# A change to a kernel

A Trainium2 kernel in raw Bass. Each change is traced through the code before it is run; then its result is given, and at the end why.

## The inputs

From the reference program:

~~~python
D_MODEL = 2048
BATCH = 1
SEQ = 256
DEPTH = 2
CHUNK = 64
N_MIXERS = 2
N_LAYERS_A = (DEPTH + 1) // 2
N_LAYERS_B = DEPTH // 2
FOX_HEADS = 16
FOX_HEAD_DIM = D_MODEL // FOX_HEADS
FOX_QKV = FOX_HEADS * FOX_HEAD_DIM
FOX_IN = 3 * FOX_QKV + FOX_HEADS
FOX_Q_BLOCK = 128
FOX_FORGET_BIAS = 3.0
SWA_Q_HEADS = 32
SWA_KV_HEADS = 4
SWA_HEAD_DIM = D_MODEL // SWA_Q_HEADS
SWA_Q = SWA_Q_HEADS * SWA_HEAD_DIM
SWA_KV = SWA_KV_HEADS * SWA_HEAD_DIM
SWA_IN = SWA_Q + 2 * SWA_KV
SWA_WINDOW = 128
SWA_WIN_CHUNKS = SWA_WINDOW // CHUNK
ROPE_THETA = 10000.0
D_FF = 11 * D_MODEL // 4
CONV_WIDTH = 3
EPS = 1e-6
kernel_name = "fox_swa_sink_convglu_hybrid"
_drawn_inputs = setup_inputs
def setup_inputs(seed: int = 0) -> dict:
    key = jax.random.key(seed)
    ks = jax.random.split(key, 17)
    def normal(k, shape, scale):
        return jax.random.normal(k, shape, jnp.float32) * scale
    out_scale = (2 * DEPTH) ** -0.5
    return {
        "x": normal(ks[0], (BATCH, SEQ, D_MODEL), 1.0),
        "attn_norm": 1.0 + normal(ks[1], (DEPTH, D_MODEL), 0.1),
        "ffn_norm": 1.0 + normal(ks[2], (DEPTH, D_MODEL), 0.1),
        "fox_w_in": normal(ks[3], (N_LAYERS_A, D_MODEL, FOX_IN), D_MODEL ** -0.5),
        "fox_f_bias": FOX_FORGET_BIAS + normal(ks[4], (N_LAYERS_A, FOX_HEADS), 0.5),
        "fox_q_norm": 1.0 + normal(ks[5], (N_LAYERS_A, FOX_HEAD_DIM), 0.1),
        "fox_k_norm": 1.0 + normal(ks[6], (N_LAYERS_A, FOX_HEAD_DIM), 0.1),
        "fox_w_out": normal(ks[7], (N_LAYERS_A, FOX_QKV, D_MODEL), FOX_QKV ** -0.5 * out_scale),
        "swa_w_in": normal(ks[8], (N_LAYERS_B, D_MODEL, SWA_IN), D_MODEL ** -0.5),
        "swa_q_norm": 1.0 + normal(ks[9], (N_LAYERS_B, SWA_HEAD_DIM), 0.1),
        "swa_k_norm": 1.0 + normal(ks[10], (N_LAYERS_B, SWA_HEAD_DIM), 0.1),
        "swa_sinks": normal(ks[11], (N_LAYERS_B, SWA_Q_HEADS), 0.5),
        "swa_w_out": normal(ks[12], (N_LAYERS_B, SWA_Q, D_MODEL), SWA_Q ** -0.5 * out_scale),
        "ffn_w_up": normal(ks[13], (DEPTH, D_MODEL, 2 * D_FF), D_MODEL ** -0.5),
        "ffn_conv_w": normal(ks[14], (DEPTH, CONV_WIDTH, D_FF), CONV_WIDTH ** -0.5),
        "ffn_conv_b": normal(ks[15], (DEPTH, D_FF), 0.02),
        "ffn_w_down": normal(ks[16], (DEPTH, D_FF, D_MODEL), D_FF ** -0.5 * out_scale),
    }
def setup_inputs(seed=0):
    import zlib
    import numpy as np
    out = dict(_drawn_inputs(seed))
    spreads = {}
    factors = {'fox_q_norm': 3.259,
     'fox_k_norm': 3.726,
     'swa_q_norm': 7.133,
     'swa_k_norm': 7.045,
     'swa_sinks': 8.0,
     'ffn_conv_b': 6.973}
    for name, (base, spread) in spreads.items():
        noise = np.random.default_rng([zlib.crc32(name.encode()), seed]).standard_normal(out[name].shape)
        drawn = base * np.exp(spread * noise) if base else spread * noise
        out[name] = __import__('jax').numpy.asarray(drawn.astype(out[name].dtype))
    for name, factor in factors.items():
        out[name] = (out[name] * factor).astype(out[name].dtype)
    return out
~~~

## The kernel

This version passes the check below. Parts that the changes do not touch are left out, as marked.

~~~python
from contextlib import ExitStack
import numpy as np
import concourse.bass as bass
from concourse import mybir
F32 = mybir.dt.float32
F32R = mybir.dt.float32r
ACT = mybir.ActivationFunctionType
ALU = mybir.AluOpType
AX_X = mybir.AxisListType.X
P = 128
D = 2048
T = 256
TT = T // P
KT = D // P
FF = 11 * D // 4
FT = FF // P
LAYERS = 2
EPS = 1e-6
FOX_H, FOX_D = 16, 128
FOX_PAIRS = FOX_H // 2
SWA_H, SWA_KV, SWA_D = 32, 4, 64
SWA_GROUPS = SWA_H // 4
CHUNK = 64
NEG = -1e30
RAW = 4
UNIT = 1024
GROUP4 = 8
DOWN_UNITS = FT // 2
UP_GROUPS = FF // 512
U_F = 0
U_FOX = U_F + 2
U_FOX_OUT = U_FOX + 12 * FOX_PAIRS
U_FFN = [U_FOX_OUT + 32, 0]
U_SWA = U_FFN[0] + 2 * GROUP4 * UP_GROUPS + 4 * DOWN_UNITS
U_SWA_OUT = U_SWA + 8 + 4 * SWA_GROUPS
U_FFN[1] = U_SWA_OUT + 32
U_END = U_FFN[1] + 2 * GROUP4 * UP_GROUPS + 4 * DOWN_UNITS
def constant_table():
    i = np.arange(P)
    parts = {}
# ... lines 41 to 45 left out
    half = SWA_D // 2
    src = np.where(i % SWA_D < half, i + half, i - half)
    parts["swap"] = (i[:, None] == src[None, :]).astype(np.float64)
    inv = np.float32(10000.0) ** (-np.arange(half, dtype=np.float32) / np.float32(half))
# ... lines 50 to 61 stand in the diff
        cols += a.shape[1]
    return np.concatenate([a.astype(np.float32) for a in parts.values()], axis=1), at
def trunk(nc, x, attn_norm, ffn_norm, fox_w_in, fox_f_bias, fox_q_norm, fox_k_norm, fox_w_out,
          swa_w_in, swa_q_norm, swa_k_norm, swa_sinks, swa_w_out, ffn_w_up, ffn_conv_w,
          ffn_conv_b, ffn_w_down, out):
    table, col = constant_table()
    consts = nc.inline_tensor(table, name="const_table").ap()
    with ExitStack() as ctx:
        def sem(name):
            return ctx.enter_context(nc.semaphore(name))
        place = [nc.sbuf_base + (-nc.sbuf_base) % 64]
        def sb(name, shape, dt=F32, at=None):
            size = int(np.prod(shape[1:])) * 4
            size += -size % 32
            if at is None:
                at = place[0]
                place[0] += size
            assert at + size <= nc.sbuf_usable_end, (name, at + size)
            return nc.alloc_sbuf_tensor_at(name, shape, dt, offset=at)
# ... lines 81 to 85 left out
        ident = sb("ident", [P, P])
# ... lines 87 to 92 left out
        rcol = sb("rcol", [P, TT])
# ... lines 94 to 99 left out
        ybuf = sb("ybuf", [P, 4, T])
        region = place[0]
# ... lines 102 to 107 stand in the diff
            inr[0] += size
            assert inr[0] <= region + FT * 2 * T * 4
            return sb(name, shape, dt, at=inr[0] - size)
        oT = rg("oT", [P, KT, 2, T], F32R)
        qs = rg("qs", [P, 2, T])
        sq = rg("sq", [P, 2, T])
# ... lines 114 to 134 stand in the diff
        fe = rg("fe", [P, T])
        fm = rg("fm", [P, T])
# ... lines 137 to 150 stand in the diff
        w_land = [sem(f"w_land{s}") for s in range(RAW)]
        x_land = [sem(f"x_land{q}") for q in range(4)]
        i_land = sem("i_land")
        c_land = sem("c_land")
        f_land = sem("f_land")
        s_land = sem("s_land")
# ... lines 157 to 159 left out
        unit_done = sem("unit_done")
        v_set = sem("v_set")
# ... lines 162 to 164 left out
        v_x = sem("v_x")
# ... lines 166 to 178 left out
        v_c = sem("v_c")
        a_cst = sem("a_cst")
        v_gain = sem("v_gain")
        a_half = sem("a_half")
        v_q1 = sem("v_q1")
# ... lines 184 to 187 left out
        a_rk = sem("a_rk")
        v_qn = sem("v_qn")
# ... lines 190 to 202 stand in the diff
        p_pv = sem("p_pv")
        v_on = sem("v_on")
        p_ot = sem("p_ot")
        a_oh = sem("a_oh")
        v_ol = sem("v_ol")
# ... lines 208 to 256 left out
        FOX_N = 2 * FOX_PAIRS
        def swa_plan():
            steps = [("unit", U_SWA + j, "k", 0, j) for j in range(3)] + [("stats", 2)]
# ... lines 260 to 282 stand in the diff
        def out_plan(base):
            if base == U_FOX_OUT:
# ... lines 285 to 293 stand in the diff
            if u < U_FOX:
                return 6
# ... lines 296 to 304 left out
        def norm_last(n):
            if n < FOX_N:
                return U_FOX + 12 * (n // 2) + 4 * (n % 2) + 3
            return U_SWA + 3 if n == FOX_N else U_SWA + 8 + 4 * (n - FOX_N - 1) + 3
        def norm_bank(n):
# ... lines 310 to 323 stand in the diff
            return (xT[:, :, :].rearrange("p (i g q) t -> p i g q t", i=2, g=2)[:, i, g, q, :],
                    gains[:, GAIN[2], :].rearrange(split, i=2, g=2)[:, i, g, q:q + 1],
                    hs[:, :, :, :].rearrange("p (i g q) h t -> p i g q h t", i=2, g=2)[:, i, g, q, :, :])
        X_LOAD, X_OUT0, X_DOWN0, X_OUT1, X_DOWN1 = (8 * n for n in range(5))
        block = ctx.enter_context(nc.Block())
        @block.sync
        def _(sp):
# ... lines 331 to 342 left out
            cs = lambda name: consts[:, col[name][0]:col[name][1]]
            for p in range(FOX_PAIRS):
                for j in range(12):
                    u = U_FOX + 12 * p + j
                    if u == RAW:
                        for dst, src in ((mean_d[:, :], cs("mean_d")), (mean_h[:, :], cs("mean_fox")),
                                         (mask[:, 0:P], cs("causal")),
                                         (qg0[:, :], fox_q_norm[0].rearrange("(p a) -> p a", a=1)),
                                         (kg[:, :], fox_k_norm[0].rearrange("(p a) -> p a", a=1))):
# ... lines 352 to 357 stand in the diff
            def ffn_loads(layer):
                base = U_FFN[layer]
                with sp.Fori(0, UP_GROUPS) as i:
                    for j in range(16):
                        w = ffn_w_up[layer].rearrange("(k p) (h g c) -> p k h g c", p=P, h=2, c=512)
                        k0 = 2 * (j % 8)
                        load(base + 16 * i + j, w[:, k0:k0 + 2, j // 8, i, :], (base + j) % RAW)
                base += 16 * UP_GROUPS
                with sp.Fori(0, 2) as i:
                    for j in range(2 * DOWN_UNITS):
                        w = ffn_w_down[layer].rearrange("(k p) (i g c) -> p k i g c", p=P, i=2, c=512)
                        k0 = 2 * (j % DOWN_UNITS)
# ... lines 370 to 389 stand in the diff
                load(U_SWA_OUT + n, rows(swa_w_out[0], 4 * (n % 4), 4, 256 * (n // 4), 256), (U_SWA_OUT + n) % RAW)
            ffn_loads(1)
            for n in range(8):
                q, t = n // 2, n % 2
                sp.wait_ge(a_out if t else v_out, q + 1)
                sp.dma_start(out[0, t * P:(t + 1) * P, 512 * q:512 * q + 512],
                             xin[:, t, 512 * q:512 * q + 512]).then_inc(o_land, 16)
            sp.wait_ge(o_land, 8 * 16)
        @block.scalar
        def _(act):
# ... lines 400 to 434 left out
            def step(s):
# ... lines 436 to 457 left out
                elif kind == "evac":
                    b = norm_bank(n)
                    act.wait_ge(unit_done, norm_last(n) + 1)
                    if n > 0:
                        act.wait_ge(v_qn, n)
                    act.activation(qs[:, :, :], ps[:, b:b + 2, 0:T], ACT.Copy).then_inc(a_half, 1)
                elif kind == "sq":
                    act.wait_ge(v_qs, n + 1)
                    act.activation(sq[:, :, :], qs[:, :, :], ACT.Square).then_inc(a_sq, 1)
# ... lines 467 to 478 stand in the diff
                    act.wait_ge(a_ln, n + 1)
                    act.activation(rb[:, :, :], lnb[:, :, :], ACT.Exp, scale=-0.5).then_inc(a_rk, 1)
                elif kind == "evac_v":
                    act.wait_ge(unit_done, v_last(n) + 1)
                    if n >= 2:
# ... lines 484 to 493 stand in the diff
                        act.wait_ge(p_pt, n - 3)
# ... lines 495 to 510 stand in the diff
                        act.wait_ge(p_pv, n - 3)
# ... lines 512 to 520 stand in the diff
                    for j in range(16):
                        conv_hi_loop(base + RAW, 16, i, j)
# ... lines 523 to 525 left out
                        if j == 7:
                            act.wait_ge(unit_done, 16 * i + (base + 8))
# ... lines 528 to 566 left out
            for n in range(8):
                act.wait_ge(v_x, n + 1)
# ... lines 569 to 572 left out
                square_x(X_LOAD + n, n)
            for s in fox_plan() + out_plan(U_FOX_OUT):
# ... lines 575 to 590 stand in the diff
            def conv_lo(u):
                slot = u % RAW
                dve.wait_ge(hi_ready, u + 1)
                tt(wlo[slot][:, :], raw[slot][:, :], whi[slot][:, :].bitcast(F32), ALU.subtract).then_inc(lo_ready, 1)
            def conv_lo_loop(first, step_, i, j):
                u0 = first + j
                slot = u0 % RAW
# ... lines 598 to 619 left out
            def step(s):
# ... lines 621 to 656 left out
                elif kind == "evac":
                    b = norm_bank(n)
                    dve.wait_ge(a_half, n + 1)
                    tt(qs[:, :, :], qs[:, :, :], ps[:, b:b + 2, T:2 * T], ALU.add).then_inc(v_q1, 1)
                    dve.wait_ge(v_q1, n + 1)
                    dve.wait_ge(a_r, 1 if n < FOX_N else 3)
                    tt(qs[:, :, :], qs[:, :, :], rbc[:, None, :].to_broadcast([P, 2, T]), ALU.mult).then_inc(v_qs, 1)
                elif kind == "qn":
# ... lines 665 to 672 stand in the diff
                        if pair >= 2:
                            dve.wait_ge(p_s, 2 * (pair - 1))
# ... lines 675 to 681 stand in the diff
                elif kind == "rot":
                    m = n - FOX_N
                    dve.wait_ge(v_qn, n + 1)
                    if m:
                        dve.wait_ge(v_qr, m)
                    tt(t1[:, :, :], tq[:, :, :], cos[:, None, :].to_broadcast([P, 2, T]), ALU.mult)
                    dve.wait_ge(p_rot, m + 1)
                    tt(t2[:, :, :], ps[:, 7, :].rearrange("p (f t) -> p f t", f=2),
# ... lines 690 to 735 stand in the diff
                def up_group(i):
                    for j in range(16):
                        conv_lo_loop(base + RAW, 16, i, j)
                        if j == 7:
                            dve.wait_ge(a_g, i + (it0 + 1))
                            tt(gbuf[:, :, 2:T + 2], gbuf[:, :, 2:T + 2], ps[:, 0:4, T:2 * T], ALU.add).then_inc(v_gate, 1)
# ... lines 742 to 832 left out
            for n in range(3, 8):
                add_square(X_LOAD + n)
# ... lines 835 to 842 stand in the diff
            for n in range(0, 8, 2):
# ... lines 844 to 846 left out
        def _(pe):
            def mm_w(slot, kj, f, width, moving, bank, first, last):
# ... lines 849 to 851 left out
                lo = lambda: pe.matmul(ps[:, bank, 0:T], wlo[slot][:, c:c + P], moving[:, 0, :], start=False, stop=False)
# ... lines 853 to 857 left out
            def unit(s):
# ... lines 859 to 868 left out
                elif kind == "v":
                    for kj in range(4):
                        k = 4 * j + kj
                        w0 = kj * 256
                        for t in range(TT):
# ... lines 874 to 878 left out
                            last = pe.matmul(o, hs[:, k, 0, tok], whi[slot][:, w0:w0 + 256], start=False,
                                             stop=k == KT - 1 and t == TT - 1)
                else:
# ... lines 882 to 888 stand in the diff
                            src = oT if kind == "o" else hs
                            last = mm_w(slot, kj, f, 2, src[:, k, :, :], b + f, k == 0, k == KT - 1)
                last.then_inc(unit_done, 1)
            def free_bank(s):
                _, u, kind, g, j = s
# ... lines 894 to 905 left out
                elif kind in "qkv":
                    if u < U_SWA + 4:
                        pe.wait_ge(v_x, X_DOWN0 + 6)
                    elif kind == "v":
                        pe.wait_ge(v_x, X_DOWN0 + 8)
                    else:
                        pe.wait_ge(v_q1, FOX_N + (1, 1, 2)[g] if g < 3 else FOX_N + 1 + g)
                else:
                    fox = u < U_FFN[0]
                    xb = X_OUT0 if fox else X_OUT1
                    if g == 0:
                        pe.wait_ge(v_qs, FOX_N if fox else FOX_N + 1 + SWA_GROUPS)
# ... lines 918 to 924 stand in the diff
            bank7 = [(v_tab, 2)]
            def take_bank7(by):
                pe.wait_ge(*bank7[0])
                bank7[0] = by
            def step(s):
# ... lines 930 to 939 left out
                    last.then_inc(p_rc, 1)
# ... lines 941 to 953 stand in the diff
                elif kind == "PT":
                    pe.wait_ge(a_ex, n + 1)
                    if n > 0:
                        pe.wait_ge(a_pt, n)
                    for a in range(3):
# ... lines 959 to 1017 stand in the diff
                pe.wait_ge(v_ss, 8 * (n + 1))
                pe.wait_ge(f_land, 6 * 16)
                pe.matmul(ps[:, b, 0:T], mean_d[:, :], ssacc[:, 0, :], start=True, stop=False)
                pe.matmul(ps[:, b, 0:T], mean_d[:, :], ssacc[:, 1, :], start=False, stop=True).then_inc(p_ss, 1)
            def ffn(layer):
                base, it0, n0 = U_FFN[layer], UP_GROUPS * layer, KT * (2 * layer + 1)
                pe.wait_ge(v_x, (X_OUT1 if layer else X_OUT0) + 7)
# ... lines 1025 to 1105 left out
def kernel(**inputs):
# ... lines 1107 to 1110 left out
    for name in _INS:
        a = np.ascontiguousarray(inputs[name])
        arrays[f"in_{name}"] = a
        args.append(nc.dram_tensor(f"in_{name}", a.shape, mybir.dt.from_np(a.dtype), kind="ExternalInput").ap())
    args.append(nc.dram_tensor("out_x", (1, T, D), F32, kind="ExternalOutput").ap())
# ... lines 1116 to 1118 left out
~~~

## The check

Each version is built for the chip and then run in the instruction-level simulator with its race detector on. The run must end, and the outputs must be finite and agree with the reference within bounds. A version can fail by a data race, a semaphore race, a deadlock, NaN or inf, wrong values, a read of memory that it has not written, or a refusal by the build. The simulator fills memory that was never written with NaN and refuses most reads of bytes that still belong to an earlier tile.

## Change 1, to the kernel above

~~~diff
--- before.py
+++ after.py
@@ -50,12 +50,6 @@
     ang = np.arange(T, dtype=np.float32)[None, :] * inv.astype(np.float32)[i % half][:, None]
     parts["cos"] = np.cos(ang)
     parts["sin"] = np.sin(ang) * np.where(i % SWA_D < half, -1.0, 1.0)[:, None]
-    qc = i // CHUNK
-    k0 = np.arange(P) // CHUNK
-    k1 = (CHUNK + np.arange(P + CHUNK)) // CHUNK
-    sees = lambda q, k: np.where((k[None, :] <= q[:, None]) & (k[None, :] >= q[:, None] - 1), 0.0, NEG)
-    parts["window0"] = sees(qc, k0)
-    parts["window1"] = sees(qc + 2, k1)
     at, cols = {}, 0
     for name, a in parts.items():
         at[name] = (cols, cols + a.shape[1])
@@ -102,6 +96,7 @@
         xin = sb("xin", [P, TT, D], at=region)
         gs = sb("gs", [P, UP_GROUPS, 4, 2, T], F32R, at=region)
         inr = [region]
+        place[0] = region + FT * 2 * T * 4
         def rg(name, shape, dt=F32):
             size = int(np.prod(shape[1:])) * 4
             size += -size % 32
@@ -114,21 +109,15 @@
         lnb = rg("lnb", [P, 2, T])
         rb = rg("rb", [P, 2, T])
         qn = rg("qn", [P, 2, 2, T])
+        own = inr[0]
         kn = rg("kn", [P, 2, 2, T])
-        tq = rg("tq", [P, 2, T])
-        t1 = rg("t1", [P, 2, T])
-        t2 = rg("t2", [P, 2, T])
-        kdup = rg("kdup", [P, SWA_KV, T])
         vt = rg("vt", [P, 2, TT, T])
         pr = rg("pr", [P, 4, 3, P])
         pT = rg("pT", [P, 4, 3, P])
         on = rg("on", [P, 2, TT, P])
         mean_h = rg("mean_h", [P, P])
-        swap = rg("swap", [P, P])
-        cos = rg("cos", [P, T])
-        sin = rg("sin", [P, T])
-        mask = rg("mask", [P, 320])
-        mask_r = rg("mask_r", [P, 320], F32R)
+        mask = rg("mask", [P, P])
+        mask_r = rg("mask_r", [P, P], F32R)
         ident_r = rg("ident_r", [P, P], F32R)
         nc_k = rg("nc_k", [P, T])
         fz = rg("fz", [P, T])
@@ -137,14 +126,34 @@
         ones_t = rg("ones_t", [P, T])
         mx = rg("mx", [P, 4, 2])
         nm = rg("nm", [P, 4, 2])
-        es = rg("es", [P, 4, 2])
         ls = rg("ls", [P, 4, 2])
         rl = rg("rl", [P, 4, 2])
         qg = rg("qg", [P, 1])
         kg = rg("kg", [P, 1])
         qg0 = rg("qg0", [P, 1])
         fb = rg("fb", [P, 1])
-        sinks = rg("sinks", [P, SWA_H])
+        inr[0] = own
+        swa_tab = rg("swa_tab", [P, 2 * P + 2 * T])
+        mean_s, swap = swa_tab[:, 0:P], swa_tab[:, P:2 * P]
+        cos, sin = swa_tab[:, 2 * P:2 * P + T], swa_tab[:, 2 * P + T:2 * P + 2 * T]
+        tq = rg("tq", [P, 2, T])
+        t1 = rg("t1", [P, 2, T])
+        t2 = rg("t2", [P, 2, T])
+        kz = rg("kz", [P, SWA_KV, 2, T])
+        vb = rg("vb", [P, 3, SWA_KV, 3 * SWA_D])
+        prs = rg("prs", [P, 4, 4, P])
+        pTs = rg("pTs", [P, 2, 4, P])
+        mxs = rg("mxs", [P, 4, 4])
+        nms = rg("nms", [P, 4, 4])
+        sds = rg("sds", [P, 4, 4])
+        ess = rg("ess", [P, 4, 4])
+        lss = rg("lss", [P, 4, 4])
+        rls = rg("rls", [P, 4, 4])
+        nsk = rg("nsk", [P, SWA_GROUPS, 2])
+        qgs = rg("qgs", [P, 1])
+        qgs0 = sb("qgs0", [P, 1])
+        kgs = sb("kgs", [P, 1])
+        sinks = sb("sinks", [P, SWA_H])
         small = sb("small", [FT, 4 * LAYERS, P], at=ybuf_at)
         grow = sb("grow", [KT, 2 * LAYERS, P], at=hf_at)
         ps = ctx.enter_context(nc.psum_tensor("ps", [P, 8, 512], F32))
@@ -190,13 +199,28 @@
         p_rot = sem("p_rot")
         v_rope = sem("v_rope")
         v_qr = sem("v_qr")
-        a_kd = sem("a_kd")
+        g_zero = sem("g_zero")
+        a_kz = sem("a_kz")
+        a_vw = sem("a_vw")
+        v_sink = sem("v_sink")
+        s_s = sem("s_s")
+        s_mx = sem("s_mx")
+        s_nm = sem("s_nm")
+        s_sd = sem("s_sd")
+        s_ex = sem("s_ex")
+        s_l = sem("s_l")
+        s_rl = sem("s_rl")
+        s_pn = sem("s_pn")
+        s_pt = sem("s_pt")
+        s_ptc = sem("s_ptc")
+        s_pv = sem("s_pv")
+        s_oh = sem("s_oh")
+        s_ol = sem("s_ol")
         a_v = sem("a_v")
         p_s = sem("p_s")
         v_mx = sem("v_mx")
         v_nm = sem("v_nm")
         a_ex = sem("a_ex")
-        v_l = sem("v_l")
         v_rl = sem("v_rl")
         p_pt = sem("p_pt")
         a_pt = sem("a_pt")
@@ -260,23 +284,23 @@
             steps += [("unit", U_SWA + 3, "k", 0, 3), ("evac", FOX_N), ("unit", U_SWA + 4, "v", 0, 0), ("rcol", 2),
                       ("sq", FOX_N), ("unit", U_SWA + 5, "v", 0, 1), ("ssq", FOX_N), ("unit", U_SWA + 6, "v", 0, 2),
                       ("qn", FOX_N), ("unit", U_SWA + 7, "v", 0, 3), ("evac_v", FOX_PAIRS), ("rot", FOX_N)]
-            chain = {4: ["sq"], 5: ["ssq"], 6: ["qn"], 7: ["rot"], 8: ["S0"], 9: ["ex0", "S1"],
-                     10: ["ex1", "PT0", "S2"], 11: ["ex2", "PV0", "PT1", "S3"], 12: ["on0", "ex3", "PV1", "PT2"],
-                     13: ["on1", "PV2", "PT3"], 14: ["on2", "OT1", "PV3"], 15: ["oh1", "on3"], 16: ["OT3"], 17: ["oh3"]}
-            before, after = ("oh", "on", "qn", "sq", "ex"), ("OT", "ssq", "rot", "PV", "PT", "S")
+            chain = {4: ["sq"], 5: ["ssq"], 6: ["qn"], 7: ["rot"], 8: ["S2_0"], 9: ["ex2_0", "S2_1"],
+                     10: ["pn2_0", "ex2_1", "PT2_0"], 11: ["pn2_1", "PV2_0", "PT2_1"], 12: ["oh2_0", "PV2_1"],
+                     13: ["oh2_1"]}
+            before, after = ("oh2", "pn2", "qn", "sq", "ex2"), ("ssq", "rot", "PV2", "PT2", "S2")
             def steps_of(slot, kinds):
-                return [(kind, FOX_N + 1 + g if kind in ("sq", "ssq", "qn", "rot") else FOX_H + 4 * g + int(what[-1]))
+                return [(kind, FOX_N + 1 + g if kind in ("sq", "ssq", "qn", "rot") else 2 * g + int(what[-1]))
                         for kind in kinds for g in range(SWA_GROUPS) for what in chain.get(slot - 4 * g, [])
-                        if what.rstrip("0123") == kind]
-            for slot in range(4 * (SWA_GROUPS - 1) + 18):
+                        if what.split("_")[0] == kind]
+            for slot in range(4 * (SWA_GROUPS - 1) + 14):
                 i = slot // 4
                 steps += steps_of(slot, before)
                 if i < SWA_GROUPS:
                     if slot % 4 == 3:
                         steps.append(("evac", FOX_N + 1 + i))
                     steps.append(("unit", U_SWA + 8 + slot, "q", i, slot % 4))
-                elif slot - 4 * SWA_GROUPS in (1, 5, 8):
-                    n = (1, 5, 8).index(slot - 4 * SWA_GROUPS)
+                elif slot - 4 * SWA_GROUPS in (1, 3, 5):
+                    n = (1, 3, 5).index(slot - 4 * SWA_GROUPS)
                     steps.append(("unit", U_SWA_OUT + n, "o", 0, n))
                 steps += steps_of(slot, after)
             return steps
@@ -285,9 +309,11 @@
                 return [("unit", base + n, "o", g, j) for n, (g, j) in OUT_ORDER[OUT_EARLY:]]
             return [("unit", base + n, "o", n // 4, n % 4) for n in range(3, 32)]
         def head_bank(h):
-            return 4 + h % 2 if h < FOX_H else 2 + h % 4
-        def out_bank(h):
-            return head_bank(h) if h < FOX_H else 7
+            return 4 + h % 2
+        def unit_bank(u):
+            return 2 + u % 4
+        def key_start(c):
+            return (0, 0, CHUNK, 2 * CHUNK)[c]
         def stats_bank(n):
             return (5, 7, 6, 7)[n]
         def proj_banks(u):
@@ -310,14 +336,15 @@
             return proj_banks(norm_last(n))
         def v_last(n):
             return U_FOX + 12 * n + 11 if n < FOX_PAIRS else U_SWA + 7
-        def out_tile(h):
-            if h < FOX_H:
-                return h, h
-            return FOX_H + (h - FOX_H) // 2, (h - FOX_H) // 2
-        def on_slot(h):
-            return out_tile(h)[0] % 2
         def x_pair(i, h):
             return xT[:, :, :].rearrange("p (i h k) t -> p i h k t", i=2, h=4)[:, i, h, :, :]
+        def q_chunks(m):
+            return qn[:, m % 2, :, :].rearrange("p f t -> p (f t)").rearrange("p (c f t) -> p c f t", f=2, t=CHUNK)
+        def out_half(u, h):
+            c0 = 2 * CHUNK * (u % 2)
+            return oT[:, 2 * (u // 2):2 * (u // 2) + 2, h, c0:c0 + 2 * CHUNK].rearrange("p f (c t) -> p f c t", c=2)
+        def out_acc(u):
+            return ps[:, unit_bank(u), 0:2 * P].rearrange("p (c f t) -> p f c t", c=2, f=2)
         GAIN = (0, 2, 1, 3)
         def down_tile(i, g, q):
             split = "p (i g q) -> p i g q"
@@ -352,6 +379,12 @@
                             sp.dma_start(dst, src).then_inc(f_land, 16)
                         sp.wait_ge(v_set, 4)
                         sp.dma_start(fb[112:128, :], fox_f_bias[0].rearrange("(p a) -> p a", a=1)).then_inc(f_land, 16)
+                    if p == 1 and j == 0:
+                        for half in range(2):
+                            sl = slice(SWA_D * half, SWA_D * half + SWA_D)
+                            sp.dma_start(qgs0[sl, :], swa_q_norm[0].rearrange("(p a) -> p a", a=1)).then_inc(s_land, 16)
+                            sp.dma_start(kgs[sl, :], swa_k_norm[0].rearrange("(p a) -> p a", a=1)).then_inc(s_land, 16)
+                        sp.dma_start(sinks[:, :], swa_sinks[0].partition_broadcast(P)).then_inc(s_land, 16)
                     load(u, rows(fox_in, 4 * (j % 4), 4, fox_cols[j // 4] + 256 * p, 256), u % RAW)
             for n, (g, j) in OUT_ORDER:
                 load(U_FOX_OUT + n, rows(fox_w_out[0], 4 * j, 4, 256 * g, 256), (U_FOX_OUT + n) % RAW)
@@ -370,20 +403,11 @@
                         load(base + 2 * DOWN_UNITS * i + j, w[:, k0:k0 + 2, i, j // DOWN_UNITS, :],
                              (base + j) % RAW)
             ffn_loads(0)
+            sp.wait_ge(unit_done, U_SWA - 8)
+            sp.dma_start(swa_tab[:, :], consts[:, col["mean_swa"][0]:col["sin"][1]]).then_inc(s_land, 16)
             for j in range(8):
                 load(U_SWA + j, rows(swa_in, 4 * (j % 4), 4, D + 256 * (j // 4), 256), (U_SWA + j) % RAW)
-            small_loads = [(t, cs(name)) for t, name in
-                           ((mean_h[:, :], "mean_swa"), (mask[:, 0:P], "window0"), (mask[:, P:320], "window1"),
-                            (swap[:, :], "swap"), (cos[:, :], "cos"), (sin[:, :], "sin"))]
-            for half in range(2):
-                sl = slice(SWA_D * half, SWA_D * half + SWA_D)
-                small_loads.append((qg0[sl, :], swa_q_norm[0].rearrange("(p a) -> p a", a=1)))
-                small_loads.append((kg[sl, :], swa_k_norm[0].rearrange("(p a) -> p a", a=1)))
-            small_loads.append((sinks[:, :], swa_sinks[0].partition_broadcast(P)))
-            sp.wait_ge(unit_done, U_SWA)
             for n in range(4 * SWA_GROUPS):
-                for dst, src in small_loads[4 * n:4 * n + 4]:
-                    sp.dma_start(dst, src).then_inc(s_land, 16)
                 u = U_SWA + 8 + n
                 load(u, rows(swa_in, 4 * (n % 4), 4, 256 * (n // 4), 256), u % RAW)
             for n in range(32):
@@ -467,12 +491,12 @@
                 elif kind == "ssq":
                     if n == FOX_N + 1:
                         act.wait_ge(v_qr, 1)
-                        for kv in range(SWA_KV):
-                            lo = SWA_D * (kv % 2)
-                            src = qn[lo:lo + SWA_D, 0, kv // 2, :]
-                            act.activation(kdup[0:SWA_D, kv, :], src, ACT.Copy)
-                            last = act.activation(kdup[SWA_D:P, kv, :], src, ACT.Copy)
-                        last.then_inc(a_kd, 1)
+                        kzp = kz[:, :, :, :].rearrange("p (f h) a t -> p f h a t", h=2)
+                        for half in range(2):
+                            src = qn[SWA_D * half:SWA_D * half + SWA_D, 0, :, :]
+                            act.activation(kzp[0:SWA_D, :, half, 0, :], src, ACT.Copy)
+                            last = act.activation(kzp[SWA_D:P, :, half, 1, :], src, ACT.Copy)
+                        last.then_inc(a_kz, 1)
                     act.wait_ge(p_ssq, n + 1)
                     act.activation(lnb[:, :, :], ps[:, 7, :].rearrange("p (f t) -> p f t", f=2), ACT.Ln,
                                    bias=eps[:, 0:1]).then_inc(a_ln, 1)
@@ -484,10 +508,20 @@
                         act.wait_ge(p_pv, 2 * (n - 1))
                     b = proj_banks(v_last(n))
                     act.wait_ge(a_rc, 1 if n < FOX_PAIRS else 2)
-                    for t in range(TT):
-                        last = act.activation(vt[:, n % 2, t, :], ps[:, b, T * t:T * (t + 1)], ACT.Copy,
-                                              scale=rcol[:, t:t + 1])
-                    last.then_inc(a_v, 1)
+                    if n < FOX_PAIRS:
+                        for t in range(TT):
+                            last = act.activation(vt[:, n % 2, t, :], ps[:, b, T * t:T * (t + 1)], ACT.Copy,
+                                                  scale=rcol[:, t:t + 1])
+                        last.then_inc(a_v, 1)
+                    else:
+                        for t in range(TT):
+                            act.activation(vb[:, 2 * t, :, SWA_D:2 * SWA_D],
+                                           ps[:, b, T * t:T * (t + 1)].rearrange("p (h d) -> p h d", d=SWA_D),
+                                           ACT.Copy, scale=rcol[:, t:t + 1]).then_inc(a_vw, 1)
+                        act.wait_ge(a_vw, 2)
+                        act.activation(vb[0:CHUNK, 1, :, SWA_D:2 * SWA_D], vb[CHUNK:P, 0, :, SWA_D:2 * SWA_D], ACT.Copy)
+                        act.activation(vb[CHUNK:P, 1, :, SWA_D:2 * SWA_D], vb[0:CHUNK, 2, :, SWA_D:2 * SWA_D],
+                                       ACT.Copy).then_inc(a_v, 1)
                 elif kind == "ex":
                     act.wait_ge(v_nm, n + 1)
                     if n >= 4:
@@ -495,16 +529,8 @@
                     r, b = n % 4, head_bank(n)
                     act.activation(pr[:, r, 0, :], ps[:, b, 0:P], ACT.Exp, bias=nm[:, r, 0:1],
                                    accum_out=ls[:, r, 0:1])
-                    if n < FOX_H:
-                        last = act.activation(pr[:, r, 1:3, :], ps[:, b, P:3 * P].rearrange("p (a c) -> p a c", a=2),
-                                              ACT.Exp, bias=nm[:, r, 1:2], accum_out=ls[:, r, 1:2])
-                    else:
-                        flat = pr[:, r, :, :].rearrange("p a c -> p (a c)")
-                        act.wait_ge(v_set, 6)
-                        act.activation(flat[:, P + CHUNK:3 * P], ps[:, b, P:P + 192], ACT.Exp,
-                                       bias=nm[:, r, 1:2], accum_out=ls[:, r, 1:2])
-                        last = act.activation(es[:, r, :], nm[:, r, :], ACT.Exp, bias=sinks[:, n - FOX_H:n - FOX_H + 1])
-                    last.then_inc(a_ex, 1)
+                    act.activation(pr[:, r, 1:3, :], ps[:, b, P:3 * P].rearrange("p (a c) -> p a c", a=2),
+                                   ACT.Exp, bias=nm[:, r, 1:2], accum_out=ls[:, r, 1:2]).then_inc(a_ex, 1)
                 elif kind == "PT":
                     act.wait_ge(p_pt, n + 1)
                     if n >= 4:
@@ -512,9 +538,29 @@
                     act.activation(pT[:, n % 4, :, :], ps[:, 6, 0:3 * P].rearrange("p (a c) -> p a c", a=3),
                                    ACT.Copy).then_inc(a_pt, 1)
                 elif kind == "oh":
-                    j, k = out_tile(n)
-                    act.wait_ge(p_ot, j + 1)
-                    act.activation(oT[:, k, 0, :], ps[:, out_bank(n), T:2 * T], ACT.Copy).then_inc(a_oh, 1)
+                    act.wait_ge(p_ot, n + 1)
+                    act.activation(oT[:, n, 0, :], ps[:, head_bank(n), T:2 * T], ACT.Copy).then_inc(a_oh, 1)
+                elif kind == "ex2":
+                    r, b = n % 4, unit_bank(n)
+                    act.wait_ge(s_nm, n + 1)
+                    act.wait_ge(g_zero, 2)
+                    if n >= 4:
+                        act.wait_ge(s_pt, n - 3)
+                    for e in range(4):
+                        keys = CHUNK if n % 2 == 0 and e < 2 else P
+                        act.activation(prs[:, r, e, 0:keys], ps[:, b, e * P:e * P + keys], ACT.Exp,
+                                       bias=nms[:, r, e:e + 1], accum_out=lss[:, r, e:e + 1])
+                    act.wait_ge(s_sd, n + 1)
+                    act.activation(ess[:, r, :], sds[:, r, :], ACT.Exp).then_inc(s_ex, 1)
+                elif kind == "PT2":
+                    act.wait_ge(s_pt, n + 1)
+                    if n >= 2:
+                        act.wait_ge(s_pv, n - 1)
+                    act.activation(pTs[:, n % 2, :, :], ps[:, 6, :].rearrange("p (e r) -> p e r", e=4),
+                                   ACT.Copy).then_inc(s_ptc, 1)
+                elif kind == "oh2":
+                    act.wait_ge(s_pv, n + 1)
+                    act.activation(out_half(n, 0), out_acc(n), ACT.Copy).then_inc(s_oh, 1)
             def ffn(layer):
                 base, it0 = U_FFN[layer], UP_GROUPS * layer
                 def up_group(i, first):
@@ -575,16 +621,21 @@
                 step(s)
             ffn(0)
             for s in swa_plan() + out_plan(U_SWA_OUT):
-                if s == ("qn", FOX_N):
-                    act.wait_ge(s_land, 11 * 16)
-                    act.activation(mask_r[:, :], mask[:, :], ACT.Copy)
-                    act.activation(ident_r[:, :], ident[:, :], ACT.Copy).then_inc(a_cst, 1)
                 step(s)
             ffn(1)
             for n in range(1, 8, 2):
                 act.wait_ge(p_out, n + 1)
                 q = n // 2
                 act.activation(xin[:, 1, 512 * q:512 * q + 512], ps[:, n, :], ACT.Copy).then_inc(a_out, 1)
+        @block.gpsimd
+        def _(pool):
+            pool.wait_ge(unit_done, U_SWA)
+            pool.memset(vb[:, :, :, 0:SWA_D], 0.0)
+            pool.memset(vb[:, :, :, 2 * SWA_D:3 * SWA_D], 0.0)
+            pool.memset(prs[:, :, 0:2, CHUNK:P], 0.0)
+            pool.memset(kz[0:SWA_D, :, 1, :], 0.0).then_inc(g_zero, 1)
+            pool.wait_ge(g_zero, 1)
+            pool.memset(kz[SWA_D:P, :, 0, :], 0.0).then_inc(g_zero, 1)
         @block.vector
         def _(dve):
             tt = dve.tensor_tensor
@@ -665,8 +716,12 @@
                     dve.wait_ge(a_rk, n + 1)
                     dve.wait_ge(v_qs, n + 1)
                     if n == FOX_N:
-                        dve.wait_ge(s_land, 11 * 16)
-                        dve.tensor_scalar(qg[:, :], qg0[:, :], SWA_D ** -0.5, None, ALU.mult).then_inc(v_gain, 1)
+                        dve.wait_ge(s_land, 6 * 16)
+                        dve.tensor_scalar(qgs[:, :], qgs0[:, :], SWA_D ** -0.5, None, ALU.mult).then_inc(v_gain, 1)
+                        for f in range(2):
+                            sl = slice(CHUNK * f, CHUNK * f + CHUNK)
+                            dve.tensor_scalar(nsk[sl, :, :], sinks[sl, :].rearrange("p (g f a) -> p g f a", f=2, a=2)[:, :, f, :],
+                                              -1.0, None, ALU.mult).then_inc(v_sink, 1)
                     dve.wait_ge(v_gain, 1 if n < FOX_N else 2)
                     if n < FOX_N:
                         pair = n // 2
@@ -675,7 +730,7 @@
                         dst = (kn if n % 2 else qn)[:, pair % 2, :, :]
                         g = kg if n % 2 else qg
                     else:
-                        dst, g = tq[:, :, :], (kg if n == FOX_N else qg)
+                        dst, g = tq[:, :, :], (kgs if n == FOX_N else qgs)
                         if n > FOX_N:
                             dve.wait_ge(p_rot, n - FOX_N)
                     dve.scalar_tensor_tensor(dst, qs[:, :, :], g[:, 0:1], rb[:, :, :], ALU.mult, ALU.mult).then_inc(v_qn, 1)
@@ -690,46 +745,60 @@
                        sin[:, None, :].to_broadcast([P, 2, T]), ALU.mult).then_inc(v_rope, 1)
                     dve.wait_ge(v_rope, m + 1)
                     if m == 2:
-                        dve.wait_ge(a_kd, 1)
+                        dve.wait_ge(a_kz, 1)
                     if m >= 3:
-                        dve.wait_ge(p_s, FOX_H + 4 * (m - 2))
-                    tt(qn[:, m % 2, :, :], t1[:, :, :], t2[:, :, :], ALU.add).then_inc(v_qr, 1)
+                        dve.wait_ge(s_s, 2 * (m - 2))
+                    if m:
+                        split = lambda a: a.rearrange("p f (c t) -> p f c t", t=CHUNK)
+                        tt(q_chunks(m).rearrange("p c f t -> p f c t"), split(t1[:, :, :]), split(t2[:, :, :]), ALU.add).then_inc(v_qr, 1)
+                    else:
+                        tt(qn[:, 0, :, :], t1[:, :, :], t2[:, :, :], ALU.add).then_inc(v_qr, 1)
                 elif kind == "S":
                     r, b = n % 4, head_bank(n)
                     dve.wait_ge(p_s, n + 1)
                     dve.reduce_max(mx[:, r, 0:1], ps[:, b, 0:P], AX_X)
-                    end = 3 * P if n < FOX_H else P + 192
-                    dve.reduce_max(mx[:, r, 1:2], ps[:, b, P:end], AX_X).then_inc(v_mx, 1)
+                    dve.reduce_max(mx[:, r, 1:2], ps[:, b, P:3 * P], AX_X).then_inc(v_mx, 1)
                     dve.wait_ge(v_mx, n + 1)
-                    if n < FOX_H:
-                        dve.tensor_scalar(nm[:, r, :], mx[:, r, :], -1.0, None, ALU.mult).then_inc(v_nm, 1)
-                    else:
-                        h = n - FOX_H
-                        dve.tensor_scalar(nm[:, r, :], mx[:, r, :], sinks[:, h:h + 1], -1.0, ALU.max, ALU.mult).then_inc(v_nm, 1)
+                    dve.tensor_scalar(nm[:, r, :], mx[:, r, :], -1.0, None, ALU.mult).then_inc(v_nm, 1)
                 elif kind == "PT":
                     r = n % 4
                     dve.wait_ge(a_ex, n + 1)
-                    if n >= FOX_H:
-                        tt(ls[:, r, :], ls[:, r, :], es[:, r, :], ALU.add).then_inc(v_l, 1)
-                        dve.wait_ge(v_l, n - FOX_H + 1)
                     dve.reciprocal(rl[:, r, :], ls[:, r, :]).then_inc(v_rl, 1)
                 elif kind == "on":
                     dve.wait_ge(p_pv, n + 1)
                     dve.wait_ge(v_rl, n + 1)
-                    j = out_tile(n)[0]
-                    if j >= 2:
-                        dve.wait_ge(p_ot, j - 1)
-                    dh = FOX_D if n < FOX_H else SWA_D
-                    c = 0 if n < FOX_H else SWA_D * (n % 2)
+                    if n >= 2:
+                        dve.wait_ge(p_ot, n - 1)
                     for t in range(TT):
-                        last = dve.tensor_scalar(on[:, on_slot(n), t, c:c + dh], ps[:, head_bank(n), t * dh:(t + 1) * dh],
+                        last = dve.tensor_scalar(on[:, n % 2, t, :], ps[:, head_bank(n), t * FOX_D:(t + 1) * FOX_D],
                                                  rl[:, n % 4, t:t + 1], None, ALU.mult)
                     last.then_inc(v_on, 1)
                 elif kind == "oh":
-                    j, k = out_tile(n)
-                    dve.wait_ge(a_oh, j + 1)
-                    tt(oT[:, k, 1, :], ps[:, out_bank(n), T:2 * T], oT[:, k, 0, :].bitcast(F32),
+                    dve.wait_ge(a_oh, n + 1)
+                    tt(oT[:, n, 1, :], ps[:, head_bank(n), T:2 * T], oT[:, n, 0, :].bitcast(F32),
                        ALU.subtract).then_inc(v_ol, 1)
+                elif kind == "S2":
+                    r, b, g = n % 4, unit_bank(n), n // 2
+                    skip = nsk[:, None, g, :].to_broadcast([P, 2, 2])
+                    two = lambda buf: buf[:, r, :].rearrange("p (c a) -> p c a", c=2)
+                    dve.wait_ge(s_s, n + 1)
+                    dve.reduce_max(mxs[:, r, :], ps[:, b, :].rearrange("p (e k) -> p e k", e=4), AX_X).then_inc(s_mx, 1)
+                    dve.wait_ge(s_mx, n + 1)
+                    dve.wait_ge(v_sink, 2)
+                    dve.scalar_tensor_tensor(two(nms), two(mxs), -1.0, skip, ALU.mult, ALU.min).then_inc(s_nm, 1)
+                    dve.wait_ge(s_nm, n + 1)
+                    tt(two(sds), two(nms), skip, ALU.subtract).then_inc(s_sd, 1)
+                elif kind == "pn2":
+                    r = n % 4
+                    dve.wait_ge(s_ex, n + 1)
+                    tt(lss[:, r, :], lss[:, r, :], ess[:, r, :], ALU.add).then_inc(s_l, 1)
+                    dve.wait_ge(s_l, n + 1)
+                    dve.reciprocal(rls[:, r, :], lss[:, r, :]).then_inc(s_rl, 1)
+                    dve.wait_ge(s_rl, n + 1)
+                    tt(prs[:, r, :, :], prs[:, r, :, :], rls[:, r, :, None].to_broadcast([P, 4, P]), ALU.mult).then_inc(s_pn, 1)
+                elif kind == "oh2":
+                    dve.wait_ge(s_oh, n + 1)
+                    tt(out_half(n, 1), out_acc(n), out_half(n, 0).bitcast(F32), ALU.subtract).then_inc(s_ol, 1)
             def ffn(layer):
                 base, it0 = U_FFN[layer], UP_GROUPS * layer
                 rms4 = rbc[:, None, :].to_broadcast([P, 4, T])
@@ -835,8 +904,6 @@
             for s in fox_plan() + out_plan(U_FOX_OUT):
                 step(s)
             ffn(0)
-            dve.wait_ge(unit_done, U_SWA)
-            dve.memset(pr[:, :, 1, 0:CHUNK], 0.0).then_inc(v_set, 1)
             for s in swa_plan() + out_plan(U_SWA_OUT):
                 step(s)
             ffn(1)
@@ -882,7 +949,10 @@
                     for kj in range(4):
                         k = 4 * j + kj
                         if kind == "o" and g <= 1:
-                            pe.wait_ge(v_ol, (0 if u < U_FFN[0] else FOX_H) + k + 1)
+                            if u < U_FFN[0]:
+                                pe.wait_ge(v_ol, k + 1)
+                            else:
+                                pe.wait_ge(s_ol, 2 * (k // 2) + 2)
                         if kind != "o" and u >= U_SWA:
                             pe.wait_ge(v_hl, 2 * KT + k + 1)
                         for f in range(2):
@@ -918,7 +988,7 @@
                     elif g == 1:
                         pe.wait_ge(a_v, FOX_PAIRS)
                         if not fox:
-                            pe.wait_ge(v_ol, 2 * FOX_H)
+                            pe.wait_ge(s_ol, 4 * KT // 4)
                         pe.wait_ge(v_qs, FOX_N if fox else FOX_N + 1 + SWA_GROUPS)
                     else:
                         pe.wait_ge(v_x, xb + g - 1)
@@ -941,13 +1011,13 @@
                 elif kind == "ssq":
                     pe.wait_ge(a_sq, n + 1)
                     take_bank7((a_ln, n + 1))
-                    pe.wait_ge(f_land if n < FOX_N else s_land, (6 if n < FOX_N else 11) * 16)
-                    pe.matmul(ps[:, 7, :], mean_h[:, :], sq[:, :, :].rearrange("p f t -> p (f t)"),
+                    pe.wait_ge(f_land if n < FOX_N else s_land, 6 * 16)
+                    pe.matmul(ps[:, 7, :], mean_h[:, :] if n < FOX_N else mean_s, sq[:, :, :].rearrange("p f t -> p (f t)"),
                               start=True, stop=True).then_inc(p_ssq, 1)
                 elif kind == "rot":
                     pe.wait_ge(v_qn, n + 1)
                     take_bank7((v_rope, n - FOX_N + 1))
-                    pe.matmul(ps[:, 7, :], swap[:, :], tq[:, :, :].rearrange("p f t -> p (f t)"),
+                    pe.matmul(ps[:, 7, :], swap, tq[:, :, :].rearrange("p f t -> p (f t)"),
                               start=True, stop=True).then_inc(p_rot, 1)
                 elif kind == "S":
                     scores(n)
@@ -959,59 +1029,75 @@
                         last = pe.transpose(ps[:, 6, a * P:(a + 1) * P], pr[:, n % 4, a, :], ident[:, :])
                     last.then_inc(p_pt, 1)
                 elif kind == "PV":
-                    fox = n < FOX_H
                     pe.wait_ge(a_pt, n + 1)
-                    pe.wait_ge(a_v, n // 2 + 1 if fox else FOX_PAIRS + 1)
-                    dh = FOX_D if fox else SWA_D
-                    c = FOX_D * (n % 2) if fox else SWA_D * ((n - FOX_H) // 8)
-                    v = (n // 2) % 2 if fox else FOX_PAIRS % 2
-                    o = lambda t: ps[:, head_bank(n), t * dh:(t + 1) * dh]
-                    pe.matmul(o(0), pT[:, n % 4, 0, :], vt[:, v, 0, c:c + dh], start=True, stop=True)
-                    pe.matmul(o(1), pT[:, n % 4, 1, :], vt[:, v, 0, c:c + dh], start=True, stop=False)
-                    pe.matmul(o(1), pT[:, n % 4, 2, :], vt[:, v, 1, c:c + dh], start=False, stop=True).then_inc(p_pv, 1)
+                    pe.wait_ge(a_v, n // 2 + 1)
+                    c = FOX_D * (n % 2)
+                    v = (n // 2) % 2
+                    o = lambda t: ps[:, head_bank(n), t * FOX_D:(t + 1) * FOX_D]
+                    pe.matmul(o(0), pT[:, n % 4, 0, :], vt[:, v, 0, c:c + FOX_D], start=True, stop=True)
+                    pe.matmul(o(1), pT[:, n % 4, 1, :], vt[:, v, 0, c:c + FOX_D], start=True, stop=False)
+                    pe.matmul(o(1), pT[:, n % 4, 2, :], vt[:, v, 1, c:c + FOX_D], start=False, stop=True).then_inc(p_pv, 1)
                 elif kind == "OT":
                     pe.wait_ge(v_on, n + 1)
-                    if n >= FOX_H:
-                        take_bank7((v_ol, out_tile(n)[0] + 1))
                     for t in range(TT):
-                        last = pe.transpose(ps[:, out_bank(n), T + t * P:T + (t + 1) * P], on[:, on_slot(n), t, :], ident[:, :])
+                        last = pe.transpose(ps[:, head_bank(n), T + t * P:T + (t + 1) * P], on[:, n % 2, t, :], ident[:, :])
                     last.then_inc(p_ot, 1)
+                elif kind == "S2":
+                    g, b = n // 2, unit_bank(n)
+                    pe.wait_ge(v_qr, g + 2)
+                    pe.wait_ge(a_kz, 1)
+                    pe.wait_ge(g_zero, 2)
+                    if n >= 4:
+                        pe.wait_ge(s_ol, n - 3)
+                    else:
+                        pe.wait_ge(a_v, FOX_PAIRS + 1)
+                        pe.wait_ge(v_q1, FOX_N + 3)
+                    for i in range(2):
+                        c = 2 * (n % 2) + i
+                        k0 = key_start(c)
+                        if c:
+                            keys = kz[:, g // 2, :, k0:k0 + P]
+                            o = ps[:, b, i * T:i * T + T].rearrange("p (a k) -> p a k", a=2)
+                        else:
+                            keys = kz[:, g // 2, :, None, 0:CHUNK].to_broadcast([P, 2, 2, CHUNK])
+                            o = ps[:, b, 0:T].rearrange("p (a r k) -> p a r k", a=2, r=2)
+                        last = pe.matmul(o, q_chunks(g + 1)[:, c, :, :].rearrange("p f t -> p (f t)"), keys, start=True, stop=True)
+                    last.then_inc(s_s, 1)
+                elif kind == "PT2":
+                    pe.wait_ge(s_pn, n + 1)
+                    if n >= 1:
+                        pe.wait_ge(s_ptc, n)
+                    else:
+                        pe.wait_ge(v_x, X_DOWN0 + 8)
+                    for e in range(4):
+                        last = pe.transpose(ps[:, 6, e * P:(e + 1) * P], prs[:, n % 4, e, :], ident[:, :])
+                    last.then_inc(s_pt, 1)
+                elif kind == "PV2":
+                    pe.wait_ge(s_ptc, n + 1)
+                    g, b = n // 2, unit_bank(n)
+                    for i in range(2):
+                        w = (0, 0, 1, 2)[2 * (n % 2) + i]
+                        o = ps[:, b, i * P:(i + 1) * P]
+                        pe.matmul(o, vb[:, w, g // 2, SWA_D:3 * SWA_D], pTs[:, n % 2, 2 * i, :], start=True, stop=False)
+                        last = pe.matmul(o, vb[:, w, g // 2, 0:2 * SWA_D], pTs[:, n % 2, 2 * i + 1, :], start=False, stop=True)
+                    last.then_inc(s_pv, 1)
             def scores(n):
                 b = head_bank(n)
-                if n < FOX_H:
-                    pair = n // 2
-                    pe.wait_ge(v_qn, 2 * pair + 2)
-                    pe.wait_ge(v_c, 1)
-                    pe.wait_ge(a_cst, 1)
-                    if n >= 2:
-                        pe.wait_ge(v_ol, n - 1)
-                    q, k = qn[:, pair % 2, n % 2, :], kn[:, pair % 2, n % 2, :]
-                    for t in range(TT):
-                        keys = (t + 1) * P
-                        o = ps[:, b, P * t:P * t + keys]
-                        pe.matmul(o, q[:, t * P:(t + 1) * P], k[:, 0:keys], start=True, stop=False)
-                        sel = ident[96:128, 112 + n:113 + n].to_broadcast([32, P])
-                        pe.matmul(o, sel, nc_k[96:128, 0:keys], start=False, stop=False)
-                        last = pe.matmul(ps[:, b, P * t + keys - P:P * t + keys], ident_r[:, :], mask_r[:, 0:P],
-                                         start=False, stop=True)
-                else:
-                    h = n - FOX_H
-                    m = h // 4 + 1
-                    pe.wait_ge(v_qr, m + 1)
-                    pe.wait_ge(a_kd, 1)
-                    pe.wait_ge(a_cst, 2)
-                    if h >= 4:
-                        pe.wait_ge(v_on, n - 3)
-                    else:
-                        pe.wait_ge(v_ol, FOX_H)
-                        pe.wait_ge(a_v, FOX_PAIRS + 1)
-                        pe.wait_ge(v_q1, FOX_N + 3)
-                    half = slice(SWA_D * (h % 2), SWA_D * (h % 2) + SWA_D)
-                    q, k = qn[half, m % 2, h % 4 // 2, :], kdup[half, h // 8, :]
-                    for t, (o0, k0, keys) in enumerate(((0, 0, P), (P, CHUNK, P + CHUNK))):
-                        o = ps[:, b, o0:o0 + keys]
-                        pe.matmul(o, q[:, t * P:(t + 1) * P], k[:, k0:k0 + keys], start=True, stop=False)
-                        last = pe.matmul(o, ident_r[:, :], mask_r[:, o0:o0 + keys], start=False, stop=True)
+                pair = n // 2
+                pe.wait_ge(v_qn, 2 * pair + 2)
+                pe.wait_ge(v_c, 1)
+                pe.wait_ge(a_cst, 1)
+                if n >= 2:
+                    pe.wait_ge(v_ol, n - 1)
+                q, k = qn[:, pair % 2, n % 2, :], kn[:, pair % 2, n % 2, :]
+                for t in range(TT):
+                    keys = (t + 1) * P
+                    o = ps[:, b, P * t:P * t + keys]
+                    pe.matmul(o, q[:, t * P:(t + 1) * P], k[:, 0:keys], start=True, stop=False)
+                    sel = ident[96:128, 112 + n:113 + n].to_broadcast([32, P])
+                    pe.matmul(o, sel, nc_k[96:128, 0:keys], start=False, stop=False)
+                    last = pe.matmul(ps[:, b, P * t + keys - P:P * t + keys], ident_r[:, :], mask_r[:, 0:P],
+                                     start=False, stop=True)
                 last.then_inc(p_s, 1)
             def mean_square(n):
                 b = stats_bank(n)
~~~

### Trace

1. The diff, hunk by hunk.
- `constant_table`: `window0` and `window1` go.
- Layout: `place[0]` moves past the `gs` area. Sliding-window (SWA) buffers restart at `own`, overlaying fox ones. `qgs0`, `kgs` and `sinks` lie past the area.
- Semaphores: `g_zero`, `a_kz`, `a_vw`, `v_sink` and the `s_*` set.
- Plan: 16 units (half a query group's tokens) replace 32 heads.
- Helpers `unit_bank`, `key_start`, `q_chunks`, `out_half`, `out_acc`.
- Sync: four gain DMAs and sinks at p == 1; `swa_tab` after `unit_done >= U_SWA - 8`.
- Scalar: `kz`, `vb`, `ex2`, `PT2`, `oh2`. GpSimd: memsets.
- Vector: `nsk`, chunked `qn`, `S2`, `pn2`, `oh2`. Tensor: `S2`, `PT2`, `PV2`, new `s_ol` waits.

2. Space in the overlay. `oT` takes 32768 bytes; `qs`, `sq`, `lnb`, `rb` 2048 each; `qn` 4096. So `own` is region + 45056. Then `swa_tab` ends at 48128, `tq/t1/t2` at 54272, `kz` at 62464, `vb` at 71680, `prs` at 79872, `pTs` at 83968, six small tiles at 84352, `nsk` at 84416, `qgs` at 84448. The limit is 90112. The growth beyond the area is 192 bytes.

3. Does the early `swa_tab` DMA overwrite live `gs`? It covers 45056..48128, which at 2048 bytes a k tile is tile 22 and half of 23. FFN down units run `k0 = 2 * (j % DOWN_UNITS)`, 22 per group, two groups per i. The last eight are j = 36..43, so j % 22 = 14..21 and k tiles 28..43. Tiles 22 and 23 are last used at j = 33, finished once `unit_done` reaches `U_SWA - 8`. No live byte is hit.

4. Can that Sync wait deadlock the weight stream? All loads of `ffn_loads(0)` precede it. The conversions run RAW = 4 units ahead, so conversion of U_SWA belongs beside unit U_SWA - 4, after the awaited U_SWA - 9. The wait is met without any load behind it.

5. Landing count. Two halves times two gains, one sinks and one table make six DMAs; both waits say `6 * 16`, the whole total, so no partial count can mislead. `swa_tab` needs `mean_swa`, `swap`, `cos`, `sin` adjacent, 128 + 128 + 256 + 256 = 768 columns. The last three print in that order; the line placing `mean_swa` is left out.

6. GpSimd. It waits `unit_done >= U_SWA`, so every `gs` read is over before it writes `vb`, `prs` and `kz`. SBUF only, so legal. Could `g_zero` precede the first memsets? The Trainium skill (GPSIMD Engine Reference) says an instruction completes only when all eight cores are done, and each core takes its share of N+1 after N; the increments sit on later memsets. `ex2` and `S2` both wait `g_zero >= 2`.

7. `kz`. For kv = 2f + half, Scalar copies keys into partitions 0..63 of a = 0 and 64..127 of a = 1. The zeros fill `kz[0:SWA_D, :, 1, :]` and `kz[SWA_D:P, :, 0, :]`, the exact complement. The source `qn[:, 0]` waits `v_qr >= 1`; its next writer, m = 2, waits `a_kz >= 1`.

8. `vb`. Windows 0 and 2 hold keys 0..127 and 128..255; window 1 takes keys 64..127 then 128..191 after `a_vw >= 2`. PE chunk c = 0,1,2,3 uses w = 0,0,1,2 with key starts 0,0,64,128: each chunk sees itself and the previous one, as the removed mask did. c = 0 has only 64 keys.

9. The missing half for c = 0. `S2` broadcasts the 64 keys twice, filling all 128 PSUM columns, so the max reads written data and is unchanged. `ex2` on even n writes 64 columns for e < 2. Is the rest of `prs` zero on each reuse? r = n % 4 sends even n to slots 0 and 2 only; full-width odd units use 1 and 3. `pn2` multiplies zeros by a finite value. The zeros survive to n = 14.

10. Slot reuse. n = 0 to 3 need no predecessor. n = 4: PE waits `s_ol >= 1` for bank 2; Scalar waits `s_pt >= 1` before rewriting `prs` slot 0, and that PT2 waited on `s_pn`, so `lss` and `ess` are free too. `pTs` slot n % 2 waits `s_pv >= n - 1`. For n = 15: `s_ol >= 12`, `s_pt >= 12`, `s_pv >= 14`. `q_chunks` for m = 3 waits `s_s >= 2`, both units of group 0; for m = 8, `s_s >= 12`, group 5.

11. PSUM. Units use banks 2..5, transposes 6, ssq and rot 7. `S2` for n < 4 waits `a_v >= 9` and `v_q1 >= FOX_N + 3`, freeing the projections. `PV2` overwrites its unit's scores after `s_ptc`, which Scalar raises after `ex2`; Vector's max came before `s_nm`. Does the second `start=True` in a bank harm the first result? The Trainium skill (PSUM page) says it clears bits, not data, and the first group has ended. Bank 6 waits `s_ptc >= n`.

12. Mathematics. Output partition is a·64 + d and column (f, t), because `vb[..., 64:192]` is V|0 and `vb[..., 0:128]` is 0|V. The head is 4g + 2f + a. `nsk` splits sinks as (g f a) with f on partition halves, agreeing with the (f t) score rows. `nms` = min(-mx, -sink) = -max; `sds` = nms + sink; the exponential joins the sum. The gain includes 64^-0.5.

13. `out_half`: u = 5 gives oT tiles 4 and 5, columns 128..255; `out_acc` orders (c f t) as f, c, t. The reader of k = 5 waits `s_ol >= 2*2 + 2 = 6`, units 4 and 5. For k = 15 it is 16. Group 1 waits 16 as well.

14. Plan order. For g = 7: S2_0 at slot 36, ex2_0 37, pn2_0 38 before PT2_0, PV2_0 39, oh2_0 40, oh2_1 41; the range is 42, so 41 is included. Out units at slots 33, 35, 37 need `s_ol` 4, 8, 12; oh2 for unit 11 is issued at slot 33, ahead of its reader on every engine. Scalar's mid-`ex2` wait on `s_sd` follows a Vector step already issued in S2. No cycle appears.

15. Removed waits. `v_set` 6 and `a_cst` 2 vanish with their producers; `v_ol >= FOX_H` for the first SWA scores is covered by the fox output projection ahead of them. Bank 7 now passes only between ssq and rot, each with its consumer's semaphore.

16. Weighing. No printed line yields a fault. The riskiest access is the `swa_tab` DMA into `gs` space, closed by the down order that leaves only tiles 28..43 after `U_SWA - 8`. What remains is the unseen place of `mean_swa`. The forecast is a pass.

Verdict before the run: it passes the check (chance of passing: 85 in 100).

### Result

The version passed the check. It also gave the right result on a Trainium2 chip.

## Why change 1 passed

A near version failed with a data race:

~~~text
RaceCondition: Serialization hazard (Pool instruction with Q7 core 0 writing SBUF partitions 64-79 then Pool instruction with Q7 core 4 writing SBUF partitions 64-79): the earlier instruction is Pool instruction #6 and engine Pool is only synchronized with Pool instructions through #4 when the current instruction issues; two Q7 cores both reading, or both writing, the same 16 SBUF partitions at the same time can corrupt data and hang the Pool engine (seen on trn2 hardware). Make the Pool engine wait for the earlier instruction's completion before it issues the current one.
Earlier instruction:
[cut]
~~~

From that version to this one:

~~~diff
--- before.py
+++ after.py
@@ -544,5 +544,5 @@
                     r, b = n % 4, unit_bank(n)
                     act.wait_ge(s_nm, n + 1)
-                    act.wait_ge(g_zero, 1)
+                    act.wait_ge(g_zero, 2)
                     if n >= 4:
                         act.wait_ge(s_pt, n - 3)
@@ -631,9 +631,10 @@
         def _(pool):
             pool.wait_ge(unit_done, U_SWA)
-            pool.memset(kz[0:SWA_D, :, 1, :], 0.0)
-            pool.memset(kz[SWA_D:P, :, 0, :], 0.0)
             pool.memset(vb[:, :, :, 0:SWA_D], 0.0)
             pool.memset(vb[:, :, :, 2 * SWA_D:3 * SWA_D], 0.0)
-            pool.memset(prs[:, :, 0:2, CHUNK:P], 0.0).then_inc(g_zero, 1)
+            pool.memset(prs[:, :, 0:2, CHUNK:P], 0.0)
+            pool.memset(kz[0:SWA_D, :, 1, :], 0.0).then_inc(g_zero, 1)
+            pool.wait_ge(g_zero, 1)
+            pool.memset(kz[SWA_D:P, :, 0, :], 0.0).then_inc(g_zero, 1)
         @block.vector
         def _(dve):
@@ -1046,5 +1047,5 @@
                     pe.wait_ge(v_qr, g + 2)
                     pe.wait_ge(a_kz, 1)
-                    pe.wait_ge(g_zero, 1)
+                    pe.wait_ge(g_zero, 2)
                     if n >= 4:
                         pe.wait_ge(s_ol, n - 3)
~~~

The easiest break was the order of the Pool memsets. The cores count from an operand's start partition, so `pool.memset(kz[SWA_D:P, :, 0, :], 0.0)` has core 0 on partitions 64-79, while the three memsets over all 128 partitions have core 4 there. Issue order does not hold one core behind another, as the Trainium skill (GPSIMD Engine Reference) warns; the message adds that two cores writing the same 16 partitions can corrupt data and hang the engine.

In the near version that memset stood second, and `pool.memset(vb[:, :, :, 0:SWA_D], 0.0)` followed with no wait. This is likely the reported pair: core 0 first, then core 4.

Here the shifted memset is last, behind `pool.wait_ge(g_zero, 1)`. That count comes from `kz[0:SWA_D]`, the fourth memset. The same page says an instruction completes only when all eight cores are done and that each core takes N+1 after its share of N, so core 4's earlier writes have ended. The four before the wait all start at partition 0 and need none among themselves. Readers wait `g_zero` 2, the last memset's count.

The trace in hindsight. Step 6 came nearest to the deciding point but only partly: it cited completion by eight cores and asked about `g_zero`'s readers, yet did not see that the memset from partition 64 puts core 0 where core 4 had been writing, nor name `pool.wait_ge(g_zero, 1)` as what orders them. Step 16 ranked the `swa_tab` DMA as riskiest; its recount holds: bytes 45056 to 48128 are tiles 22 and half of 23, and tiles 28 to 43 remain in use.

Steps 5 and 16 rested on the left-out place of `mean_swa`; the pass settles that doubt for this run. Step 15's claim about bank 7 also leans on unprinted lines. The other counts (84448 bytes, `s_ol` 4, 8, 12 and 16, slot 41) recount correctly.

To carry over. When Pool memsets with different start partitions touch the same partitions, work out which Q7 core writes each 16-partition block, and look for a Pool wait that covers the earlier memset's completion (its own count or, as here, a later memset's), or an explicit drain, wherever the core changes, even if the bytes are disjoint.
